# A change to a kernel

A Trainium2 kernel in Tile. Each change is traced through the code before it is run; then its result is given, and at the end why.

## The inputs

From the reference program:

~~~python
D_MODEL = 1024
BATCH = 1
SEQ = 1024
DEPTH = 2
N_MIXERS = 3
EXPAND = 2
D_INNER = EXPAND * D_MODEL
GLA_HEADS = 4
GLA_DK = D_MODEL // GLA_HEADS
GLA_DV = D_INNER // GLA_HEADS
GLA_RANK = 16
GLA_GATE_NORM = 16.0
GLA_CHUNK = 64
DSA_HEADS = 16
DSA_HEAD_DIM = D_INNER // DSA_HEADS
IDX_HEADS = 8
IDX_DIM = 64
TOPK_MAX = 256
Q_BLOCK = 128
ATTN_SCALE = DSA_HEAD_DIM ** -0.5
INDEX_SCALE = (IDX_HEADS ** -0.5) * (IDX_DIM ** -0.5)
CONV_WIDTH = 31
ROPE_THETA = 500000.0
DSA_ROT_DIM = DSA_HEAD_DIM // 4
IDX_ROT_DIM = IDX_DIM // 4
PLE_DIM = 256
ALPHA = (2 * DEPTH) ** 0.25
BETA = (8 * DEPTH) ** -0.25
NORM_EPS = 1e-5
GLA_IN = 2 * GLA_HEADS * GLA_DK + 2 * D_INNER + GLA_RANK
DSA_IN = 2 * D_INNER + 2 * DSA_HEAD_DIM + IDX_HEADS * IDX_DIM + IDX_DIM + IDX_HEADS
CONV_IN = 3 * D_INNER
kernel_name = 'hybrid_gla_dsa_conformer_deepnorm'
_drawn_inputs = setup_inputs
def setup_inputs(seed: int = 0) -> dict:
    key = jax.random.key(seed)
    ks = jax.random.split(key, 24)
    n_gla = len(range(0, DEPTH, N_MIXERS))
    n_dsa = len(range(1, DEPTH, N_MIXERS))
    n_conv = len(range(2, DEPTH, N_MIXERS))
    def normal(k, shape, scale):
        return jax.random.normal(k, shape, jnp.float32) * scale
    x = normal(ks[0], (BATCH, SEQ, D_MODEL), 1.0)
    p = normal(ks[1], (DEPTH, BATCH, SEQ, PLE_DIM), 1.0)
    offsets = jax.random.randint(ks[2], (BATCH, 1), 0, 1024, dtype=jnp.int32)
    positions = offsets + jnp.arange(SEQ, dtype=jnp.int32)[None, :]
    return {
        'x': x,
        'p': p,
        'positions': positions,
        'gla_w_in': normal(ks[3], (n_gla, D_MODEL, GLA_IN), D_MODEL ** -0.5),
        'gla_w_a2': normal(ks[4], (n_gla, GLA_RANK, GLA_HEADS * GLA_DK), GLA_RANK ** -0.5),
        'gla_b_a': normal(ks[5], (n_gla, GLA_HEADS * GLA_DK), 0.1),
        'gla_gn_g': 1.0 + normal(ks[6], (n_gla, D_INNER), 0.02),
        'gla_w_out': normal(ks[7], (n_gla, D_INNER, D_MODEL), BETA * D_INNER ** -0.5),
        'dsa_w_in': normal(ks[8], (n_dsa, D_MODEL, DSA_IN), D_MODEL ** -0.5),
        'dsa_w_out': normal(ks[9], (n_dsa, D_INNER, D_MODEL), BETA * D_INNER ** -0.5),
        'conv_w_in': normal(ks[10], (n_conv, D_MODEL, CONV_IN), D_MODEL ** -0.5),
        'conv_dw_w': normal(ks[11], (n_conv, CONV_WIDTH, D_INNER), CONV_WIDTH ** -0.5),
        'conv_dw_b': normal(ks[12], (n_conv, D_INNER), 0.02),
        'conv_ln_g': 1.0 + normal(ks[13], (n_conv, D_INNER), 0.02),
        'conv_ln_b': normal(ks[14], (n_conv, D_INNER), 0.02),
        'conv_w_out': normal(ks[15], (n_conv, D_INNER, D_MODEL), BETA * D_INNER ** -0.5),
        'ln_g': 1.0 + normal(ks[16], (DEPTH, D_MODEL), 0.02),
        'ln_b': normal(ks[17], (DEPTH, D_MODEL), 0.02),
        'ple_w': normal(ks[18], (DEPTH, PLE_DIM, D_MODEL), 0.5 * PLE_DIM ** -0.5),
        'ple_gate_w': normal(ks[19], (DEPTH, D_MODEL, D_MODEL), D_MODEL ** -0.5),
    }
def setup_inputs(seed=0):
    import zlib
    import numpy as np
    out = dict(_drawn_inputs(seed))
    spreads = {}
    factors = {'gla_w_a2': 2.724, 'gla_b_a': 6.041, 'gla_gn_g': 8.0}
    for name, (base, spread) in spreads.items():
        noise = np.random.default_rng([zlib.crc32(name.encode()), seed]).standard_normal(out[name].shape)
        drawn = base * np.exp(spread * noise) if base else spread * noise
        out[name] = __import__('jax').numpy.asarray(drawn.astype(out[name].dtype))
    for name, factor in factors.items():
        out[name] = (out[name] * factor).astype(out[name].dtype)
    return out
~~~

## The kernel

This version passes the check below. Parts that the changes do not touch are left out, as marked.

~~~python
import heapq
import math
from contextlib import ExitStack
from itertools import cycle
import concourse.bass as bass
import concourse.tile as tile
from concourse import mybir
from concourse._compat import with_exitstack
F32 = mybir.dt.float32
F32R = mybir.dt.float32r
BF16 = mybir.dt.bfloat16
F16 = mybir.dt.float16
# ... lines 13 to 15 left out
OP = mybir.AluOpType
PSUM = bass.MemoryType.PSUM
D = 1024
L = 1024
NH = 2
HT = 512
NK = 8
GH = 4
# ... lines 24 to 40 left out
class Flow:
    def __init__(self, nc):
        self.pe = nc.tensor
        self.now, self.n, self.heap, self.pacers = 0.0, 0, [], []
    def mm(self, out, lhsT, rhs, start, stop):
        n = out.shape[-1] if len(out.shape) == 2 else math.prod(out.shape[1:])
        slow = lhsT.dtype != BF16 and (lhsT.dtype == F32 or n < 256)
        self.pe.matmul(out, lhsT, rhs, start=start, stop=stop)
        self.now += n * (4 if slow else 1) / 2400.0
    def transpose(self, out, in_, ident):
        self.pe.transpose(out, in_, ident)
        self.now += 0.109
    def at(self, t, fn):
        heapq.heappush(self.heap, (t, self.n, fn))
        self.n += 1
    def after(self, dt, fn):
        self.at(self.now + dt, fn)
    def chain(self, *steps):
        (_, first), rest = steps[0], steps[1:]
        first()
        if rest:
            self.after(rest[0][0], lambda: self.chain((0, rest[0][1]), *rest[1:]))
    def req(self, *have):
        if not all(have):
            raise NotReady
    def ordered(self, steps):
        count = [0]
        def wrap(i, f):
            def g():
                self.req(count[0] == i)
                f()
                count[0] += 1
            return g
        return [wrap(i, f) for i, f in enumerate(steps)]
    def one(self, late):
        t, _, fn = heapq.heappop(self.heap)
# ... lines 77 to 92 left out
    def need(self, have):
        late = []
        while not have():
            if self.one(late):
                self.put_back(late)
                late = []
        self.put_back(late)
# ... lines 100 to 106 left out
    def run(self, *gens):
        for g in gens:
            for _ in g:
                self.pace()
class Weights:
    def __init__(self, nc, pool, seq):
        self.nc, self.pool, self.seq = nc, pool, seq
        self.nd = self.ns = self.nu = self.part = 0
        self.due = 0.0
        self.staged, self.parts = {}, {}
# ... lines 117 to 119 left out
    def step(self):
# ... lines 121 to 123 left out
        if i == 0:
            self.loads(n + 1)
            self.parts[n] = tuple(self.pool.tile([128, 1024], F32R, tag=t, name=t, bufs=4) for t in ("whi", "wlo"))
        st = self.staged[n]
        hi, lo = self.parts[n]
# ... lines 129 to 141 left out
            st = self.pool.tile([128, 1024], F32, tag="wst", name="wst", bufs=2)
# ... lines 143 to 151 left out
class Background:
# ... lines 153 to 156 left out
    def pace(self, now):
        if self.gen is not None and now >= self.due:
            self.due = max(self.due, now - 2.0) + self.gap
# ... lines 160 to 169 left out
def trunk_kernel(ctx, tc, x_tok, x_T, p_T, pos, freq, g_q, g_k, g_v, g_z, g_a, g_a2, g_ba, g_gn, g_o,
                 d_q, d_k, d_v, d_z, d_qi, d_ki, d_o, ln_gb, ple_c, gate_c, out):
    nc = tc.nc
    act, dve, pool = nc.scalar, nc.vector, nc.gpsimd
    fl = Flow(nc)
    mm, after, chain = fl.mm, fl.after, fl.chain
    cp = ctx.enter_context(tc.tile_pool(name="cp", bufs=1))
    wp = ctx.enter_context(tc.tile_pool(name="wp", bufs=1))
    xp = ctx.enter_context(tc.tile_pool(name="xp", bufs=1))
    dp = ctx.enter_context(tc.tile_pool(name="dp", bufs=1, space=bass.MemoryType.DRAM))
    ctx.enter_context(tc.manual_schedule())
    def open_pool(stack, name, **kw):
        return stack.enter_context(tc.tile_pool(name=name, bufs=1, reuse_waits="tile", **kw))
    layer0 = ExitStack()
    lp = open_pool(layer0, "lp")
    pp = open_pool(layer0, "pp", space=PSUM)
    seq = []
    def out_keys(w, g):
        return [(("o", g, ch, c), w[g, ch, c]) for ch in range(2) for c in range(2)]
# ... lines 189 to 196 left out
    for half in range(NH):
        for h in range(GH):
            seq += [(("v", h, c), g_v[h, c]) for c in range(4)]
            if h == 0:
                seq += z_keys(0)
            seq += [(("q", 2 * h + d), g_q[2 * h + d]) for d in range(2)]
            seq += [(("k", 2 * h + d), g_k[2 * h + d]) for d in range(2)]
            seq += out_keys(g_o, h - 1) if h else []
            if h < GH - 1:
                seq += z_keys(h + 1)
# ... lines 207 to 229 stand in the diff
    fl.pacers += [W.pace, bg.pace]
    negs = cp.tile([128, 128], F32, name="negs")
    iota = negs.bitcast(I32)
    pool.iota(iota, pattern=[[1, 128]], base=0, channel_multiplier=-1)
    ident = cp.tile([128, 128], F32, name="ident")
    dve.tensor_scalar(ident, iota, 0.0, None, op0=OP.is_equal)
    cmask = cp.tile([128, 128], U8, name="cmask")
    dve.tensor_scalar(cmask, iota, 0.0, None, op0=OP.is_ge)
# ... lines 238 to 245 stand in the diff
    pool.iota(kflip, pattern=[[128, 8]], base=-254, channel_multiplier=1, allow_small_or_imprecise_dtypes=True)
    ba = cp.tile([128, 8], F32, name="ba")
    gn = cp.tile([128, 16], F32, name="gn")
    lngb = cp.tile([128, 2, 2, 8], F32, name="lngb")
    fq = cp.tile([128, 4], F32, name="fq")
    Afs = []
    for i in range(2):
        t = lp.tile([128, 128], F32, name=f"Af{i}")
        pool.memset(t, 0.0)
        Afs.append(t)
    wa2f = lp.tile([128, 256], F32, name="wa2f")
# ... lines 257 to 263 stand in the diff
    rope_s = dp.tile([4, 128, L], F32, name="rope_s")
    kv_s = dp.tile([6, 128, HT], F32, name="kv_s")
    sc_s = dp.tile([3, 128, L], F32, name="sc_s")
    psum = [pp, 3]
    def pbank():
        return psum[0].tile([128, 512], F32, tag="pb", name="pb", bufs=psum[1])
    def lo_part(lo, src, hi):
        dve.tensor_sub(lo, src, hi.bitcast(F32))
    def split(hi, lo, src, done=None):
        def second():
            lo_part(lo, src, hi)
            if done:
# ... lines 276 to 282 stand in the diff
        def put(self, k, src, alloc=None):
            xh, xl = alloc(k) if alloc else (x_tile(), x_tile())
            def done():
                self.t[k] = xh, xl
            split(xh, xl, src, done)
        def __getitem__(self, k):
            fl.need(lambda: self.t[k] is not None)
            return self.t[k]
    def fm_block(key, X, evac):
        hi, lo = W.take(key)
        ps = pbank()
        n = 0
        for k in range(NK):
            xh, xl = X[k]
            ks = slice(k * 128, k * 128 + 128)
            for l, r in ((hi, xh), (hi, xl), (lo, xh)):
                mm(ps, l[:, ks], r, n == 0, n == 23)
# ... lines 300 to 304 left out
    def narrow(w, n, t):
        st = wp.tile([128, NK, 16], F32, tag="wsm", name="wsm")
# ... lines 307 to 309 left out
        def fill():
            act.activation(t8[:, :, 0:n], st[:, :, :n], AF.Copy)
# ... lines 312 to 314 left out
    def narrow_mm(X, w8):
        ps = pbank()
        i = 0
        for k in range(NK):
            for r in X[k]:
                mm(ps, w8[:, k, :], r, i == 0, i == 15)
# ... lines 321 to 332 left out
    def a_phase(X, wah):
        ps = narrow_mm(X, wah)
        A = t2k("ah", F32R, 4)
# ... lines 336 to 361 left out
            def f():
                act.activation(ta[:, d], ta[:, d], AF.Exp, scale=-1.0)
                act.activation(ta[:, d], ta[:, d], AF.Ln, bias=1.0)
            return f
        def scan(d):
            def f():
                for c in range(4):
                    cs = slice(c * 128, c * 128 + 128)
                    dve.tensor_tensor_scan(m[:, d, cs], m[:, d, cs], ta[:, d, cs], 0.0,
                                           op0=OP.add, op1=OP.subtract)
# ... lines 372 to 392 left out
    def v_phase(u, X):
        h = u["h"]
        banks = [pbank(), pbank()] + [pp.tile([128, 512], F32, tag="U", name="U", bufs=2) for _ in range(2)]
        for c in range(4):
            hi, lo = W.take(("v", h, c))
            for t in range(4):
                ts = slice(t * 128, t * 128 + 128)
                for kk in range(2):
                    xh, xl = X[2 * c + kk]
                    ws = slice(kk * 512, kk * 512 + 512)
                    first, last = c == 0 and kk == 0, c == 3 and kk == 1
# ... lines 404 to 407 left out
                if c == 3:
                    vh, vl = t2k("v", F32R), t2k("v", F32R)
                    def done(vh=vh, vl=vl, t=t):
                        u["v"][t] = vh, vl
                    split(vh, vl, banks[t], done)
    def qk_phase(u, X):
        h = u["h"]
        qh = lp.tile([128, 2, HT], F32R, tag="qh", name="qh")
        ql = lp.tile([128, 2, HT], F32R, tag="ql", name="ql")
        def ev_q(d):
            def f(ps):
                fl.need(lambda: "q" in u)
                q = u["q"][:, d]
                def done():
                    if d:
                        u["qhl"] = qh, ql
                chain((0, lambda: dve.scalar_tensor_tensor(q, ps, 1.0 / 16.0, q, op0=OP.mult, op1=OP.mult)),
                      (0.9, lambda: split(qh[:, d], ql[:, d], q, done)))
            return f
        def ev_k(d):
            def f(ps):
                dve.tensor_mul(u["k"][:, d], ps, u["k"][:, d])
# ... lines 430 to 434 left out
    def z_phase(u, X):
        h = u["h"]
        zt = lp.tile([128, 4, HT], F32, tag="z", name="z", bufs=2)
        for b in range(4):
            def ev(ps, b=b):
# ... lines 440 to 446 left out
    def core_steps(u):
        h, half = u["h"], u["half"]
        fl.need(lambda: "qhl" in u and "D" in u)
        q, k, Dt, v = u["q"], u["k"], u["D"], u["v"]
        qh, ql = u["qhl"]
        u["ss"] = cp.tile([128, 4], F32, tag="ss", name="ss", bufs=2)
        u["rs"] = cp.tile([128, 4], F32, tag="rs", name="rs", bufs=2)
        st = {}
# ... lines 455 to 458 left out
        def make_S(c):
            parts = [[lp.tile([128, 512], F32R, tag=f"S{n}{d}", name="S") for n in "hl"] for d in range(2)]
# ... lines 461 to 463 left out
                def f():
                    dve.scalar_tensor_tensor(parts[d][1], R[h][:, d], Dt[:, d, c:c + 1], parts[d][0].bitcast(F32),
                                             op0=OP.mult, op1=OP.subtract)
                    if d:
                        st["S", c] = parts
                        st["made", c] = True
                return f
            chain((0, high(0)), (0.6, high(1)), (0.5, low(0)), (0.6, low(1)))
        def s1(c):
            def f():
# ... lines 474 to 476 left out
                tr = pp.tile([128, 3, 128], F32, tag="tr", name="tr")
# ... lines 478 to 502 left out
            def f():
                if not makes_state(c):
                    return
                fl.req(("kt", c) in st, v[c] is not None, not has_state(c) or ("made", c) in st)
                kh, kl = st.pop(("kt", c))
                vh, vl = v[c]
                for d in range(2):
                    ps = pp.tile([128, 512], F32, tag="U", name="U", bufs=2)
                    mm(ps, kh[:, d], vh, True, False)
                    mm(ps, kh[:, d], vl, False, False)
                    mm(ps, kl[:, d], vh, False, True)
                    if has_state(c):
                        dve.scalar_tensor_tensor(R[h][:, d], R[h][:, d], Dt[:, d, c:c + 1], ps,
                                                 op0=OP.mult, op1=OP.add)
                    else:
                        dve.tensor_copy(R[h][:, d], ps)
            return f
        def s3(c):
            def f():
                cs = slice(c * 128, c * 128 + 128)
                fl.req(("A", c) in st, v[c] is not None, not has_state(c) or ("S", c) in st)
                Ah, Al = st.pop(("A", c))
                vh, vl = v[c]
                ps = pp.tile([128, 512], F32, tag="o", name="o")
                ops = [(Ah, vh), (Al, vh), (Ah, vl)]
                if has_state(c):
                    for d, (sh, sl) in enumerate(st.pop(("S", c))):
                        ops += [(qh[:, d, cs], sh), (ql[:, d, cs], sh), (qh[:, d, cs], sl)]
                for i, (l, r) in enumerate(ops):
                    mm(ps, l, r, i == 0, i == len(ops) - 1)
                ot = lp.tile([128, 512], F32, tag="ot", name="ot", bufs=2)
                dve.tensor_copy(ot, ps)
                junk = lp.tile([128, 512], BF16, tag="junk", name="junk")
                act.activation(junk, ps, AF.Square, accum_out=u["ss"][:, c:c + 1])
                st["o", c] = ot
                u["late"] = c == 3
                if c < 3:
                    after(0.3, lambda: make_S(c + 1))
            return f
        def s4(c):
            def f():
                cs = slice(c * 128, c * 128 + 128)
                fl.req(("o", c) in st, "z" in u, h == 0 or u["prev"].get("out", 0) > c)
                ot = st.pop(("o", c))
                ps = pp.tile([128, 4, 128], F32, tag="oT", name="oT")
                for b in range(4):
                    fl.transpose(ps[:, b], ot[:, b * 128:b * 128 + 128], ident)
                uf = lp.tile([128, 4, 128], F32, tag="uf", name="uf", bufs=2)
                uh, ul = t2k("u", F32R), t2k("u", F32R)
                def done():
                    rc = slice(c, c + 1)
                    pool.tensor_scalar(u["rs"][:, rc], u["ss"][:, rc], 1.0 / 512.0, EPS, op0=OP.mult, op1=OP.add)
                    pool.tensor_tensor(u["rs"][:, rc], u["rs"][:, rc], mhalf[:, rc], op=OP.pow)
                    u["u"][c] = uh, ul
                chain((0, lambda: dve.tensor_mul(uf, ps, u["z"][:, :, cs])),
                      (0.8, lambda: split(uh, ul, uf.rearrange("p b t -> p (b t)"), done)))
# ... lines 559 to 561 left out
    def accumulate(parts, U, y, ch, rs=None, norm=None):
        nb = 2 * len(parts)
        for t in range(4):
            ps = pbank()
            n = 0
            for b in range(nb):
                uh, ul = U(t, b)
# ... lines 569 to 583 left out
    def out_phase(u, y, norm=None):
# ... lines 585 to 587 left out
        for ch in range(2):
# ... lines 589 to 593 left out
    def load_p(layer, half, alloc):
        P = []
        for k in range(2):
            st = xp.tile([128, HT], F32, tag="xst", name="xst", bufs=2)
            nc.sync.dma_start(st, p_T[layer, k, :, half * HT:half * HT + HT])
            ph, pl = alloc(), alloc()
            after(3.0, lambda ph=ph, pl=pl, st=st: split(ph, pl, st))
            P.append((ph, pl))
        return P
# ... lines 603 to 611 left out
            def stats():
                for c in range(2):
                    dve.bn_stats(st8[:, t, c], y[:, t, c * 512:c * 512 + 512])
                dve.bn_aggr(mv[:, t], st8[:, t])
                power()
# ... lines 617 to 622 left out
    def tail(layer, Pt, y, y_done, final, tp, xps, x_alloc, tmp, turned=None):
        ple = [tp.tile([128, 4, HT], F32, tag="z", name="ple", bufs=2) for _ in range(2)]
        X1 = [None] * NK
        X = XT()
# ... lines 627 to 635 left out
        for c in range(2):
            hi, lo = W.take(("p", layer, c))
            for b in range(4):
                ps = pbank()
                n = 0
                for k in range(2):
                    ph, pl = Pt[k]
# ... lines 643 to 660 left out
        for b in range(NK):
            def ev(ps, b=b):
                sg = tmp()
                def gated():
                    dve.tensor_mul(sg, sg, ple[b // 4][:, b % 4])
                    dve.tensor_add(X1[b], X1[b], sg)
# ... lines 667 to 700 left out
    def rope(x, c, s, swap, tmp, then):
        ab = []
        def first():
# ... lines 704 to 708 left out
        def second():
            dve.tensor_add(x, *ab)
        chain((0, lambda: None), (0.8, first), (1.6, second), (0.7, then))
    def small_head(half, X, f32t, alloc, qalloc, tmp, spsum, kih, kil, res):
# ... lines 713 to 730 left out
        def weights():
            pt = spsum()
# ... lines 733 to 751 left out
    def small_kv(half, X, f32t, alloc, tmp, spsum, kh, kl, vh, vl, res):
        hs = slice(half * HT, half * HT + HT)
        ch, sh = alloc(F32), alloc(F32)
# ... lines 755 to 757 left out
        def ev_k(ps):
            def done():
                res["k"] = True
# ... lines 761 to 763 left out
        def ev_v(ps):
            def turn():
                pt = spsum()
                for t in range(4):
                    fl.transpose(pt[:, t * 128:t * 128 + 128], vf[:, t * 128:t * 128 + 128], ident)
                def done():
                    res["v"] = True
# ... lines 771 to 784 left out
            def f():
                fl.req(res["q"][i] is not None, "w" in res, "ki" in res)
                e2 = max(e, 256)
                ps = ipsum()
                q = res["q"][i][:, t * 128:t * 128 + 128]
                mm(ps[:, :e2], q, kih[:, a:a + e2], True, False)
                mm(ps[:, :e2], q, kil[:, a:a + e2], False, True)
                r = rtile()
                w = res["w"][:, t, i:i + 1]
                d = sc[:, a:a + e]
                def add():
                    if i == 0:
                        dve.tensor_scalar(d, r[:, :e], w, None, op0=OP.mult)
                    else:
                        dve.scalar_tensor_tensor(d, r[:, :e], w, d, op0=OP.mult, op1=OP.add)
                    if i == 7 and a + e == n:
                        dve.copy_predicated(sc[:, n - 128:], fmask, negs)
                chain((0, lambda: act.activation(r[:, :e], ps[:, :e], AF.Relu)), (0.8, add))
            return f
        return fl.ordered([step(i, a, e) for i in range(8) for a, e in cuts(n)])
    def topk_steps(Ts, scs, sp, junk, tmp, on_act=()):
# ... lines 806 to 864 left out
        for j in range(nt):
# ... lines 866 to 870 left out
            dve.tensor_scalar(rem[:, j:j + 1], cnt[:, j:j + 1], -1.0, float(TOPK), op0=OP.mult, op1=OP.add)
# ... lines 872 to 877 left out
            dve.scalar_tensor_tensor(c, c, rem[:, j:j + 1], e, op0=OP.is_le, op1=OP.mult)
# ... lines 879 to 881 left out
            dve.tensor_scalar(bias_t[Ts[j]], c, -1.0, HIDE, op0=OP.add, op1=OP.mult)
            yield
    def causal_bias(T):
        n = 128 * T
        if n:
            pool.memset(bias_t[T][:, :n], 0.0)
        dve.tensor_scalar(bias_t[T][:, n:n + 128], fmask, -HIDE, None, op0=OP.mult)
    def spread(steps, start, length):
        for i, f in enumerate(steps):
            fl.at(start + length * (i + 0.5) / len(steps), f)
    B = 512 * 24 / 2400.0
    ups = lambda: pp.tile([128, 512], F32, tag="U", name="U", bufs=2)
    def start_half(half):
        X = XT()
        units = [{"half": half, "h": h, "last": half == NH - 1, "v": [None] * 4, "u": [None] * 4} for h in range(GH)]
        X.y = xp.tile([128, 4, D], F32, tag="y", name="y")
# ... lines 898 to 901 left out
        def feed():
# ... lines 903 to 907 left out
                load(k, 2)
            if half == 0:
                nc.sync.dma_start(ba, g_ba)
# ... lines 911 to 916 stand in the diff
                if k == 2:
                    wah = narrow(g_a, 16, lp.tile([128, 1024], F32R, tag="e2", name="wah"))
                    g_load(0)
            g_split(units[0])
            units[0]["wah"] = wah()
            yield
        return X, units, feed()
    def feed_by(feeder, start, gap):
        due = [start]
        def feed_more(now):
            if now >= due[0]:
                due[0] = now + gap
# ... lines 929 to 932 left out
        fl.pacers.append(feed_more)
    for half in range(NH):
        hs = slice(half * HT, half * HT + HT)
        if half == 0:
            X, units, feeder = start_half(0)
# ... lines 938 to 941 left out
        else:
            X, units, feeder = nxt
        y = X.y
        def load_y(y=y, half=half):
            nc.sync.dma_start(y, x_tok[half * HT:(half + 1) * HT, :].rearrange("(t p) d -> p t d", p=128))
            for t in range(4):
                pool.tensor_scalar(y[:, t], y[:, t], ALPHA, 0.0, op0=OP.mult, op1=OP.add)
        if half == 0:
            for T in range(2):
                causal_bias(T)
        for h, u in enumerate(units):
            if h == 0:
                fl.run(v_phase(u, X))
                for _ in feeder:
# ... lines 956 to 959 left out
                def first_z():
                    zp = z_phase(u, X)
                    for i, _ in enumerate(zp):
# ... lines 963 to 974 left out
            bulk, n = [], 0
# ... lines 976 to 987 left out
            if h == GH - 1:
                Pt = load_p(0, half, lambda: t2k("ah", F32R, 4))
            else:
                fl.need(lambda: u.get("late"))
        norm, y_done = norm_steps(y, lp)
# ... lines 993 to 995 left out
        def gate_x(k):
            if k < 4:
                return t2k("u", F32R), t2k("u", F32R)
            if k < 6:
                return tuple(lp.tile([128, 512], F32R, tag=f"S{n}{k - 4}", name="S") for n in "hl")
            if k == 6:
                gate_x.q = [lp.tile([128, 2, HT], F32R, tag=t, name=t) for t in ("qh", "ql")]
            return tuple(t[:, k - 6] for t in gate_x.q)
        X = XT()
        def final(b, t, X=X, hs=hs):
            nc.sync.dma_start(x2s[b, :, hs], t)
            X.put(b, t)
        fl.run(tail(0, Pt, y, y_done, final, lp, ups, gate_x,
                    lambda: lp.tile([128, HT], F32, tag="uf", name="sg", bufs=2)))
        if half == 0:
            alloc = lambda dt=F32R: t2k("v", dt)
            zz = [lp.tile([128, 4, HT], F32, tag="z", name="zz", bufs=2) for _ in range(2)]
            zi = iter([zz[i // 4][:, i % 4] for i in range(8)])
            f32t = lambda: next(zi)
            tmp = lambda: lp.tile([128, HT], F32, tag="uf", name="rt", bufs=2)
            res = {}
            kih, kil = alloc(), alloc()
            fl.run(small_head(0, X, f32t, alloc, lambda: t2k("u", F32R), tmp, ups, kih, kil, res))
            kh, kl, vh, vl = alloc(), alloc(), alloc(), alloc()
            tags = cycle((("U", 2), ("o", 1), ("U", 2), ("oT", 1)))
            def ipsum():
                tag, bufs = next(tags)
                return pp.tile([128, 512], F32, tag=tag, name="ix", bufs=bufs)
            scs = [sc0[:, 0:384], sc0[:, 384:896]]
            rt = lambda: lp.tile([128, HT], F32, tag="ot", name="rl", bufs=2)
            steps = [f for T in (2, 3) for f in index_steps(T, scs[T - 2], res, kih, kil, ipsum, rt)]
            spread(steps, fl.now + 1.5, 2 * B + 4.5)
            nxt = start_half(1)
            next(nxt[2])
            def kv():
                for i, _ in enumerate(small_kv(0, X, f32t, alloc, tmp, ups, kh, kl, vh, vl, res)):
                    if i == 8:
                        feed_by(nxt[2], fl.now + 0.7, 1.2)
                    yield
            fl.run(kv())
            fl.drain()
            for i, t in enumerate((kih, kil, kh, kl, vh, vl)):
                nc.sync.dma_start(kv_s[i], t.bitcast(F32))
            bg.set(topk_steps([2, 3], scs, cp, lambda: lp.tile([128, 512], BF16, tag="tkj", name="tkj"),
                              lambda: lp.tile([128, HT], F16, tag="tk", name="tk", bufs=2)), 3.0)
        else:
            fl.drain()
    layer0.close()
# ... lines 1044 to 1050 stand in the diff
    vT = [l1.tile([128, 8, 128], F32R, name=f"vT{i}") for i in range(2)]
    tabs = [l1.tile([32, HT], F32, name=f"tab{i}") for i in range(2)]
    scp = ExitStack()
# ... lines 1054 to 1060 stand in the diff
    tmp2 = lambda: small_tile("rt")
# ... lines 1062 to 1069 stand in the diff
            rope(qf[0:32], tabs[0], tabs[1], swap_h, tmp2, lambda: split(qh, ql, qf, done))
        yield from fm_block(("dq", h), X, ev)
    def dz_phase(st, h, X):
        def ev(ps):
            fl.need(lambda: h < 3 or ("u", h - 3) in st)
            z = small_tile("z", F32, 3)
            def gate():
                dve.scalar_tensor_tensor(z, z, 1.0, ps, op0=OP.add, op1=OP.mult)
                st["z", h] = z
            chain((0, lambda: act.activation(z, ps, AF.Tanh, scale=0.5)), (0.7, gate))
        yield from fm_block(("dz", h), X, ev)
    def load_x2(X, y, half):
        for i in range(2):
            nc.sync.dma_start(tabs[i], rope_s[i, 0:32, half * HT:(half + 1) * HT])
        def load(k):
            st = xp.tile([128, HT], F32, tag="xst", name="xst", bufs=2)
            nc.sync.dma_start(st, x2s[k, :, half * HT:(half + 1) * HT])
            return st
        X.y = y()
        st = load(0)
# ... lines 1090 to 1095 left out
            yield
    def by_token(y, k, st):
        ps = pbank()
        for t in range(4):
# ... lines 1100 to 1120 stand in the diff
                    ps = spsum()
                    for i, (l, r) in enumerate(((qh, kT[0]), (qh, kT[1]), (ql, kT[0]))):
                        mm(ps[:, :e2], l[:, ts_], r[:, a:a + e2], i == 0, i == 2)
                    dve.tensor_tensor_reduce(P[:, a:a + e], ps[:, :e], bias_t[T][:, a:a + e], op0=OP.add, op1=OP.min,
                                             scale=-ATTN_SCALE, scalar=lim, accum_out=mx)
                    lim = mx
# ... lines 1127 to 1190 stand in the diff
            h = 2 * js[0] + b
            fl.need(lambda: ("u", h) in st)
            return tuple(x[:, t * 128:t * 128 + 128] for x in st["uhl", h])
        yield from accumulate(parts, U, y, ch, None, norm)
        if ch:
            st["out"] = 2 * js[-1] + 2
    def gate_tiles(tp):
# ... lines 1198 to 1207 stand in the diff
    f32t = lambda: ip.tile([128, HT], F32, tag="zf", name="zf", bufs=3)
    kI = [ip.tile([128, L], F32R, name=f"kI{i}") for i in range(2)]
    for i in range(2):
        nc.sync.dma_start(kI[i][:, 0:HT].bitcast(F32), kv_s[i])
    nb = slice(HT, L)
    res, st = {}, {}
    fl.run(small_head(1, X, f32t, alloc, lambda: ip.tile([128, HT], F32R, tag="u", name="qi", bufs=8), tmp2,
                      spsum, kI[0][:, nb], kI[1][:, nb], res))
# ... lines 1216 to 1219 left out
    steps = [f for T in range(4, 8) for f in index_steps(T, scs[T - 4], res, kI[0], kI[1], spsum, rt)]
    spread(steps, fl.now + 2.0, 50.0)
    v0, v1 = (vT[i][:, 4:].rearrange("p t d -> p (t d)") for i in range(2))
    fl.run(small_kv(1, X, f32t, alloc, tmp2, spsum, kT[0][:, nb], kT[1][:, nb], v0, v1, res))
    X = XT()
    for _ in load_x2(X, lambda: xp.tile([128, 4, D], F32, tag="y", name="y"), 0):
# ... lines 1226 to 1232 stand in the diff
        hs = slice(half * HT, half * HT + HT)
        atp = ExitStack()
        ap = open_pool(atp, "at")
        if half == 0:
# ... lines 1237 to 1272 stand in the diff
        tlp = ExitStack()
        tp = open_pool(tlp, "tl")
        turned = []
        gx = gate_tiles(tp)
        tail_gen = tail(1, Pt, y, y_done, lambda b, t, hs=hs: nc.sync.dma_start(out[b * 128:(b + 1) * 128, hs], t),
                        tp, spsum, lambda k: (next(gx), next(gx)), tmp1, turned)
        if half == 0:
            X = XT()
            feeder = load_x2(X, lambda: xp.tile([128, 4, D], F32, tag="y", name="y"), 1)
            due = [fl.now + 8.0]
            def feed_more(now):
                if now >= due[0] and turned:
                    due[0] = now + 1.6
# ... lines 1286 to 1289 left out
            fl.pacers.append(feed_more)
        fl.run(tail_gen)
        fl.drain()
        if half == 0:
            for _ in feeder:
# ... lines 1295 to 1301 left out
def _layout(i):
# ... lines 1303 to 1306 left out
    r["x_T"] = i["x"][0].T.reshape(NK, 128, L)
# ... lines 1308 to 1313 left out
    r["g_ba"] = i["gla_b_a"][0].reshape(8, 128).T
    r["g_gn"] = i["gla_gn_g"][0].reshape(16, 128).T
# ... lines 1316 to 1354 left out
~~~

## The check

Each version is built for the chip and then run in the instruction-level simulator with its race detector on. The run must end, and the outputs must be finite and agree with the reference within bounds. A version can fail by a data race, a semaphore race, a deadlock, NaN or inf, wrong values, a read of memory that it has not written, or a refusal by the build. The simulator fills memory that was never written with NaN and refuses most reads of bytes that still belong to an earlier tile. Tile gives a tile its slot at its first write; tiles of one tag take their slots in the order in which the code first writes them, while other ready work may be reordered; a deadlock over slots is found when the kernel is built.

## Change 1, to the kernel above

~~~diff
--- before.py
+++ after.py
@@ -207,23 +207,33 @@
         seq += out_keys(g_o, GH - 1)
         seq += tail_keys(0)
         seq += small_keys()
-    def slot_outs(h):
-        g = h // 4 - 1
-        return [((2 * g, 2 * g + 1), h % 4)] if h >= 4 and h % 4 < 2 else []
-    last_outs = [((6, 7), ch) for ch in range(2)]
-    def do_keys(outs):
-        return [(("do", j, ch), d_o[j // 2, ch, j % 2]) for js, ch in outs for j in js]
-    dq = lambda h: (("dq", h), d_q[h])
-    dz = lambda h: (("dz", h), d_z[h])
+    def slots(half):
+        yield [("z", 1)] if half == 0 else [("z", 0), ("q", 1), ("z", 1)]
+        for h in range(16):
+            units = [("q", h + 2)] if h < 14 else []
+            if h < 12:
+                units.append(("z", h + 2))
+            elif h > 13:
+                units.append(("z", h))
+            g = h // 4 - 1
+            if g >= 0 and h % 4 == 0:
+                units.append(("o", (2 * g, 2 * g + 1), 0))
+            elif g >= 0 and h % 4 == 1:
+                units.insert(0, ("o", (2 * g, 2 * g + 1), 1))
+            elif h > 13:
+                units.append(("o", (6,), h - 14))
+            yield units
+    def first_units(half):
+        return [("q", 0), ("z", 0), ("q", 1)] if half == 0 else [("q", 0)]
+    last_outs = [("o", (7,), ch) for ch in range(2)]
+    def unit_keys(u):
+        if u[0] == "o":
+            return [(("do", j, u[2]), d_o[j // 2, u[2], j % 2]) for j in u[1]]
+        return [(("d" + u[0], u[1]), (d_q if u[0] == "q" else d_z)[u[1]])]
     for half in range(NH):
-        seq += [dq(0), dz(0), dq(1)]
-        for h in range(16):
-            if h + 2 < 16:
-                seq.append(dq(h + 2))
-            if h + 1 < 16:
-                seq.append(dz(h + 1))
-            seq += do_keys(slot_outs(h))
-        seq += do_keys(last_outs)
+        for units in (first_units(half), *slots(half), last_outs):
+            for u in units:
+                seq += unit_keys(u)
         seq += tail_keys(1)
     W = Weights(nc, wp, seq)
     bg = Background()
@@ -238,8 +248,6 @@
     fmask = cp.tile([128, 128], U8, name="fmask")
     dve.tensor_scalar(fmask, iota, 0.0, None, op0=OP.is_gt)
     pool.memset(negs, NEG)
-    zeros = cp.tile([128, 128], BF16, name="zeros")
-    pool.memset(zeros, 0.0)
     mhalf = cp.tile([128, 4], F32, name="mhalf")
     dve.memset(mhalf, -0.5)
     kflip = cp.tile([128, 8], F32, name="kflip")
@@ -257,7 +265,7 @@
     pool.memset(wa2f, 0.0)
     R = [lp.tile([128, 2, 512], F32, name=f"R{h}") for h in range(GH)]
     carry = cp.tile([128, GH, 2], F32, name="carry")
-    cp.tile([128, 88], F32, name="pad")
+    cp.tile([128, 24], F32, name="pad")
     sc0 = lp.tile([128, 896], F32, name="sc0")
     bias_t = {T: cp.tile([128, 128 * T + 128], BF16, name=f"bias{T}") for T in range(4)}
     x2s = dp.tile([NK, 128, L], F32, name="x2s")
@@ -276,7 +284,7 @@
                 done()
         chain((0, lambda: act.activation(hi, src, AF.Copy)), (0.9, second))
     def x_tile():
-        return xp.tile([128, HT], F32R, tag="x", name="x", bufs=18)
+        return xp.tile([128, HT], F32R, tag="x", name="x", bufs=16)
     class XT:
         def __init__(self):
             self.t = [None] * NK
@@ -911,6 +919,8 @@
                 nc.sync.dma_start(gn, g_gn)
                 nc.sync.dma_start(lngb, ln_gb)
                 nc.sync.dma_start(fq, freq)
+            else:
+                yield
             for k in range(NK):
                 X.put(k, raw[:, k])
                 yield
@@ -1044,7 +1054,7 @@
     ctx1 = ctx.enter_context(ExitStack())
     l1 = open_pool(ctx1, "l1")
     pp = open_pool(ctx1, "pp1", space=PSUM)
-    psum[:] = [pp, 2]
+    psum[:] = [pp, 3]
     for T in range(4, 8):
         bias_t[T] = l1.tile([128, 128 * T + 128], BF16, name=f"bias{T}")
     kT = [l1.tile([128, L], F32R, name=f"kT{i}") for i in range(2)]
@@ -1054,7 +1064,7 @@
     sp = open_pool(scp, "sc")
     scs = [sp.tile([128, 128 * T + 128], F32, name=f"sc{T}") for T in range(4, 8)]
     def spsum():
-        return pp.tile([128, 512], F32, tag="S", name="S", bufs=3)
+        return pp.tile([128, 512], F32, tag="S", name="S", bufs=4)
     def small_tile(tag, dt=F32, bufs=2):
         return l1.tile([128, HT], dt, tag=tag, name=tag, bufs=bufs)
     tmp1 = lambda: small_tile("uf")
@@ -1062,8 +1072,8 @@
     def q_phase(st, h, X):
         def ev(ps):
             qf = small_tile("qf")
-            fl.need(lambda: h < 3 or st.get(("A", h - 3)) == 3)
-            qh, ql = small_tile("q", F32R, 6), small_tile("q", F32R, 6)
+            fl.need(lambda: h < 2 or st.get(("A", h - 2)) == 3)
+            qh, ql = small_tile("q", F32R, 4), small_tile("q", F32R, 4)
             def done():
                 st["q", h] = qh, ql
             act.activation(qf, ps, AF.Copy)
@@ -1100,21 +1110,24 @@
             fl.transpose(ps[:, t * 128:t * 128 + 128], st[:, t * 128:t * 128 + 128], ident)
         act.activation(y[:, :, k * 128:k * 128 + 128], ps.rearrange("p (t c) -> p t c", c=128), AF.Copy,
                        scale=ALPHA)
-    def attend(st, h, half, ap):
-        stats = lambda n: ap.tile([128, 1], F32, tag="st" + n, name="st" + n, bufs=8)
+    def attend(st, h, half, ap, sq, turn_at):
+        base = 4 * half
+        groups = [[(j, max(0, min(j - base, 2)))] for j in range(base + 2)] + [[(base + 2, 2), (base + 3, 2)]]
+        G, nb = len(groups), half + 1
         def get(*keys):
             fl.req(*(k in st for k in keys))
             return [st[k] for k in keys]
         def A(t):
             def f():
-                T = 4 * half + t
+                T = base + t
                 n = 128 * T + 128
                 (qh, ql), = get(("q", h))
-                fl.req(h < 2 or st["tr"] >= (h - 1) * len(trs))
+                fl.req(h == 0 or ("D", h - 1, t) in st)
                 st["A", h] = t
                 ts_ = slice(t * 128, t * 128 + 128)
-                P = ap.tile([128, n], F32, tag=f"P{t}", name="P", bufs=2)
-                mx, sm = stats("m"), stats("s")
+                P = ap.tile([128, n], F32, tag=f"P{t}", name="P")
+                ms = ap.tile([128, 2], F32, tag="ms", name="ms", bufs=8)
+                mx, sm = ms[:, 0:1], ms[:, 1:2]
                 lim = 3.0e38
                 for a, e in cuts(n):
                     e2 = max(e, 256)
@@ -1127,64 +1140,74 @@
                 def scaled():
                     dve.reciprocal(sm, sm)
                     pool.tensor_scalar(P, P, sm, 0.0, op0=OP.mult, op1=OP.add)
-                    st["P", h, t] = P
+                    st["P", h, t] = True
+                def turned():
+                    fl.req(("P", h, t) in st, st["x"] == nb * h)
+                    dve.transpose(sq.rearrange("p (j t r) -> p j t r", t=4, r=32)[:, :n // 32, t],
+                                  P.rearrange("p (j r) -> p j r", r=32))
+                    st["D", h, t] = True
                 chain((0, lambda: None),
                       (0.9, lambda: act.activation(P, P, AF.Exp, scale=-1.0, bias=mx, accum_out=sm)),
                       (0.7 + n / 1200.0, scaled))
+                fl.at(max(fl.now + 2.2 + n / 400.0, turn_at + n / 700.0 * t), turned)
             return f
-        base = 4 * half
-        groups = [[(j, max(0, min(j - base, 2)))] for j in range(base + 2)] + [[(base + 2, 2), (base + 3, 2)]]
-        def tr(g):
+        def move(i):
             def f():
-                Ps = get(*(("P", h, t) for t in range(4)))
-                fl.req(st["tr"] - st["pv"] < 3, st["tr"] - st["ev"] < 2)
-                st["tr"] += 1
-                pt = pp.tile([128, 4, 128], F32, tag="pt", name="pt", bufs=2)
-                n = 0
-                for j, t0 in groups[g]:
-                    for t in range(t0, 4):
-                        if j <= base + t:
-                            fl.transpose(pt[:, n], Ps[t][:, j * 128:j * 128 + 128], ident)
-                        else:
-                            mm(pt[:, n], zeros, zeros, True, True)
-                        n += 1
+                get(*(("D", h, t) for t in range(4)))
+                fl.req(st["x"] == nb * h + i, st["pv"] >= (h * G - (0 if i else G - 4) if half else (h - 1) * G))
+                PT = ap.tile([128, 4, HT], F32R, tag=f"PT{i}", name="PT", bufs=2 - half)
+                sq4 = sq.rearrange("p (j b c) -> p j b c", b=4, c=128)
+                for a in range(4):
+                    for b in range(4):
+                        nc.sync.dma_start(PT[32 * b:32 * b + 32, :, 128 * a:128 * a + 128].bitcast(F32),
+                                          sq4[32 * a:32 * a + 32, 4 * i:4 * i + 4, b])
+                st["x"] += 1
+                st["PT", h, i] = PT
+            return f
+        def parts(g):
+            def f():
+                (j, t0), n = groups[g][0], len(groups[g])
+                PT, = get(("PT", h, j // 4))
+                fl.req(st["sp"] - st["pv"] < 3)
+                st["sp"] += 1
+                lo = PT[:, j % 4:j % 4 + n].rearrange("p j (a c) -> p j a c", c=128)[:, :, :, 32 * t0:]
                 ph = ap.tile([128, HT], F32R, tag="ph", name="ph", bufs=3)
-                pl = ap.tile([128, HT], F32R, tag="pl", name="pl", bufs=3)
-                n *= 128
-                def done():
-                    st["PT", h, g] = ph, pl
-                    st["ev"] += 1
-                split(ph[:, :n], pl[:, :n], pt.rearrange("p t s -> p (t s)")[:, :n], done)
+                hi = ph[:, :n * (HT - 128 * t0)].rearrange("p (j a c) -> p j a c", j=n, a=4)
+                def second():
+                    (dve if half else pool).tensor_sub(lo, lo.bitcast(F32), hi.bitcast(F32))
+                    st["parts", h, g] = hi, lo
+                chain((0, lambda: act.activation(hi, lo.bitcast(F32), AF.Copy)), (0.8, second))
             return f
         def pv(g):
             first, last = g == 0, g == len(groups) - 1
             def f():
-                (ph, pl), *z = get(("PT", h, g), *([("z", h)] if last else []))
-                fl.req(h < 6 or st["out"] >= h - 5, not first or st.get("done", -1) == h - 1)
+                (ph, pl), *z = get(("parts", h, g), *([("z", h)] if last else []))
+                fl.req(not first or st.get("done", -1) == h - 1, not last or h < 5 or st["out"] >= h - 4)
                 st["pv"] += 1
                 if first:
                     st["o", h] = pp.tile([128, HT], F32, tag="o", name="o")
-                    st["uhl", h] = tuple(ap.tile([128, HT], F32R, tag="u", name="u", bufs=12)
-                                         for _ in range(2))
                 o = st["o", h]
-                c = 0
-                for j, t0 in groups[g]:
-                    n = 512 - 128 * t0
+                o3 = o.rearrange("p (a c) -> p a c", c=128)
+                for n, (j, t0) in enumerate(groups[g]):
                     for i, (l, r) in enumerate(((vT[0], ph), (vT[0], pl), (vT[1], ph))):
-                        mm(o[:, t0 * 128:], l[:, j], r[:, c:c + n], first and i == 0, j == base + 3 and i == 2)
-                    c += n
+                        mm(o3[:, :, 32 * t0:], l[:, j], r[:, n], first and i == 0, j == base + 3 and i == 2)
                 if last:
-                    uh, ul = st["uhl", h]
+                    uh, ul = st["uhl", h] = tuple(ap.tile([128, HT], F32R, tag="u", name="u", bufs=10)
+                                                  for _ in range(2))
                     uf = tmp1()
                     st["done"] = h
+                    by_tile = lambda x, a: x.rearrange("p (t a q) -> p t a q", t=4, a=4)[:, :, a]
+                    def gated():
+                        for a in range(4):
+                            dve.scalar_tensor_tensor(by_tile(uf, a), o3[:, a].rearrange("p (t q) -> p t q", t=4),
+                                                     0.5, by_tile(z[0], a), op0=OP.mult, op1=OP.mult)
                     def done():
                         st["u", h] = True
-                    chain((0, lambda: dve.scalar_tensor_tensor(uf, o, 0.5, z[0], op0=OP.mult, op1=OP.mult)),
-                          (0.8, lambda: split(uh, ul, uf, done)))
+                    chain((0, gated), (1.1, lambda: split(uh, ul, uf, done)))
             return f
-        trs = [tr(g) for g in range(len(groups))]
-        pvs = [pv(g) for g in range(len(groups))]
-        return [fl.ordered(x) for x in ([A(t) for t in range(4)], trs, pvs)]
+        n = range(len(groups))
+        return [fl.ordered(x) for x in ([A(t) for t in range(4)], [parts(g) for g in n], [pv(g) for g in n],
+                                     [move(i) for i in range(nb)])]
     def dsa_out(st, js, ch, y, norm=None):
         parts = [W.take(("do", j, ch)) for j in js]
         def U(t, b):
@@ -1198,10 +1221,8 @@
         for tag, bufs in (("z", 3), ("qf", 2), ("rt", 2)):
             for _ in range(bufs):
                 yield small_tile(tag, F32R, bufs)
-        for _ in range(2):
-            yield x_tile()
         while True:
-            yield tp.tile([128, HT], F32R, tag="gx", name="gx", bufs=7)
+            yield tp.tile([128, HT], F32R, tag="gx", name="gx", bufs=9)
     ixp = ExitStack()
     ip = open_pool(ixp, "ip")
     alloc = lambda dt=F32R: ip.tile([128, HT], dt, tag="v", name="v", bufs=4)
@@ -1226,7 +1247,11 @@
         fl.now += 0.5
         fl.pace()
     y = X.y
-    fl.run(q_phase(st, 0, X), dz_phase(st, 0, X), q_phase(st, 1, X))
+    def unit(u, norm=None):
+        if u[0] == "o":
+            return dsa_out(st, u[1], u[2], y, norm)
+        return (q_phase if u[0] == "q" else dz_phase)(st, u[1], X)
+    fl.run(*(unit(u) for u in first_units(0)))
     fl.drain()
     ixp.close()
     for half in range(NH):
@@ -1237,36 +1262,34 @@
             tk = lambda: sp.tile([128, L], F16, tag="tk", name="tk", bufs=2)
             bg.set(topk_steps([4, 5, 6, 7], scs, l1, tk, tk, on_act=(1, 2, 3)), 1.8)
         else:
-            fl.run(q_phase(st, 0, X), dz_phase(st, 0, X), q_phase(st, 1, X))
-        st["tr"] = st["ev"] = st["pv"] = st["out"] = 0
-        S = [attend(st, h, half, ap) for h in range(16)]
-        core = 11.2 if half else 4.7
-        start = fl.now
-        spread(S[0][0], start, 3.0)
-        start += 1.0
-        for h in range(16):
-            outs = slot_outs(h)
-            n = (h + 2 < 16) + (h + 1 < 16) + sum(len(js) for js, _ in outs)
-            dur = n * B + core
-            A_next = S[h + 1][0] if h + 1 < 16 else []
-            _, trs, pvs = S[h]
-            spread(A_next, start - (3.0 if h else 0.0), dur)
-            spread(trs, start, dur * 0.95)
-            spread(pvs, start + 4.5, dur * 0.95)
-            start += dur
-        for h in range(16):
-            bulk = []
-            if h + 2 < 16:
-                bulk.append(q_phase(st, h + 2, X))
-            if h + 1 < 16:
-                bulk.append(dz_phase(st, h + 1, X))
-            fl.run(*bulk)
-            for js, ch in slot_outs(h):
-                fl.run(dsa_out(st, js, ch, y))
-        Pt = load_p(1, half, lambda: small_tile("q", F32R, 6))
+            fl.run(*(unit(u) for u in first_units(1)))
+        sq = ap.tile([128, (4 * half + 4) * HT], F32, name="sq")
+        pool.memset(sq, 0.0)
+        st["x"] = st["sp"] = st["pv"] = st["out"] = 0
+        core = 8.6 if half else 3.6
+        plan = list(slots(half))
+        durs = [sum(len(u[1]) if u[0] == "o" else 1 for u in units) * B + (core if h >= 0 else core / 2)
+                for h, units in enumerate(plan, -1)]
+        starts = [fl.now + sum(durs[:i]) for i in range(len(durs))]
+        S = [attend(st, h, half, ap, sq, starts[h] + (8.8 if half else 7.0)) for h in range(16)]
+        for h, (start, dur) in enumerate(zip(starts, durs), -1):
+            if h >= 0:
+                _, parts, pvs, moves = S[h]
+                if half:
+                    fl.at(start - 4.0, moves[0])
+                    fl.at(start + 0.3, moves[1])
+                else:
+                    fl.at(start - 2.5, moves[0])
+                spread(parts, start + (8.0 if half else 5.5), dur - (8.4 if half else 6.5))
+                spread(pvs, start + (9.6 if half else 7.5), dur - (9.4 if half else 7.5))
+            if h < 15:
+                spread(S[h + 1][0], start + 0.8, dur - (11.0 if half else 7.3))
+        for units in plan:
+            fl.run(*(unit(u) for u in units))
+        Pt = load_p(1, half, lambda: small_tile("q", F32R, 4))
         norm, y_done = norm_steps(y, l1)
-        for js, ch in last_outs:
-            fl.run(dsa_out(st, js, ch, y, norm if ch else None))
+        for u in last_outs:
+            fl.run(unit(u, norm if u[2] else None))
         fl.drain()
         st.clear()
         atp.close()
~~~

### Trace

1. Hunks in order.
 - Weight order: `slots`, `first_units`, `last_outs` and `unit_keys` replace the old list.
 - `zeros` removed; `pad` 88 to 24 words; `x` bufs 18 to 16; one more `yield` in the half-1 feeder.
 - PSUM: `pb` 2 to 3, `S` 3 to 4, `pt` removed. Tag `q` 6 to 4, with its guard moved to `h - 2`.
 - `attend`: PE transposes replaced by `dve.transpose` into `sq`, DMAs into `PT{i}`, a hi/lo split in place, and permuted output columns. Tag `u` 12 to 10.
 - `gate_tiles`: two `x` tiles replaced by `gx` 9. The main loop is rescheduled through `unit`.

2. PSUM banks: `pb` 3 + `S` 4 + `o` 1 = 8. The old sum was 2+3+2+1 = 8. The only visible writer of `pt` was the removed `tr`. Closed.

3. Does the weight order equal the take order? Both sides iterate `first_units`, `slots`, `last_outs`, and `fl.run` takes its generators in turn. Coverage of q: 0, 1, then 2..15 from h=0..13. Coverage of z in half 0: 0, 1, then 2..13 from h=0..11, then 14 and 15; half 1 gets z0 and z1 in its first slot. Outs: (0,1) at h=4,5; (2,3) at 8,9; (4,5) at 12,13; (6) at 14,15; (7) last. Each j gets both ch. For `js=(6,)`, `U` gives heads 12 and 13. The left-out body of `accumulate` takes its block count from `nb = 2 * len(parts)`.

4. Layout. `sq` viewed as (j t r) has 16 blocks j in half 0 and 32 in half 1, and `n // 32` peaks at 512/32=16 and 1024/32=32. A 32x32 block transpose gives sq[32a+c, j', t, r] = P of query 128t+32a+r, key 32j'+c. `move` copies `sq4[32a:32a+32, 4i:4i+4, b]`, where j' = 4j+b, to PT[32b+c, j, 128a+32t+r]. So the PT partition is key 32b+c of block j, and the column is (a, t, r). Source and destination are both [32, 4, 128]. The partition step is in dim 0 only, as the Trainium skill's DMA rules demand.

5. Are the unwritten parts of `sq` read? Yes: tile t=0 of half 0 writes j' < 4, while the DMAs move all 16. `pool.memset(sq, 0.0)` fills them, and every head writes the same extents, so zeros stay. Key block base+3 with t=2 is multiplied as zero, which is the causal value. All 16 DMAs of a move cover 4 x 512 columns on all 128 partitions, so no PT byte is left unwritten.

6. `parts`: t0=0 gives [128,1,4,128], t0=1 gives c=96, and the last group gives [128,2,4,64], which is 512 columns of `ph`. `hi` has the same shape. `lo` becomes lo − hi in place after ACT has read it; Tile orders the two. Pool touches SBUF only. In `pv`, `o3[:, :, 32*t0:]` matches `r[:, n]`; the smallest is 4*64=256 columns. The first matmul covers all 512 columns with start. The last group has j=base+2 and base+3, with stop on the final one.

7. Output order: `o3[:, a]` as (t q) is [128,4,32], and `by_tile(uf, a)` picks column 128t+32a+q. z uses the same view. The permutation is undone. Only one tensor input is in PSUM.

8. Is `o` reused too early with one buffer? `gated` is step 0 of `chain`, so it is called before `pv` returns; the next head needs `done == h-1`. Closed.

9. Slots of P: one buffer per t. A(h,t) requires ("D", h-1, t), which is set after the transpose that reads P is issued. `ms` has 8 buffers, two heads of four, behind the same guard. Overwriting `sq` for head h requires `st["x"] == nb*h`, so all moves of h−1 are issued and Tile orders the write after those DMAs.

10. Slots of PT. Half 1 has G=7 and one buffer. Move 0 needs pv >= 7h−3, so groups 0..3 of h−1, the users of PT0, are issued. Move 1 needs 7h. Half 0: two buffers, needs 3(h−1). `ph`: sp−pv < 3 with 3 buffers. All match.

11. Tag `u`: 10 buffers, five heads. Head 5's last pv needs out >= 1, and out becomes 4 in slot 5's first unit, which needs heads 0..3 only. Head 9 needs 5 and gets 8 in slot 9. Head 13 needs 9 and gets 12. Head 15 needs 11. z(h+2) in slot h needs u(h−1): in slot 6, z8 needs u5, whose out condition is met by then. z14 needs u11, z15 needs u12. No circular need.

12. Tag `q`: 4 buffers, two heads; q(h) waits for A(h−2) == 3, and that step issues its matmuls before returning. Is `load_p` safe, whose four tiles take q14's and q15's slots? A(15) is spread over slot 14, and slot 15 adds about 18.8 (half 1) or 13.8 (half 0) before it. The split comes 3.0 later. Only a large slip of the schedule would break this.

13. Half 0, slot −1: duration 5.12+1.8=6.9, so `dur - 7.3` is negative and the A steps are queued in reverse. `ordered` raises NotReady for the later ones, as every step queued early does; they run once A(0) has.

14. `x` with 16 buffers holds exactly one XT. Layer 1's next XT is put after the last q and z matmuls of the half; `gate_tiles` no longer takes from it.

15. SBUF: change in half 0 of layer 1, in bytes: x −4096, zeros −256, pad −256, q −4096, P −5120, pl −6144, u −4096, stats about −256, sq +8192, PT +16384. Sum +256. Half 1: P −13312, sq +16384, PT +16384, also +256. The absolute total includes left-out tiles, so it cannot be formed. The growth is small but the kernel is clearly tight.

16. `dve.transpose` on fp32: the Trainium skill gives 32x32 blocks SBUF to SBUF and both dims here divide by 32. It does not say whether four-byte elements or a blockwise strided output are accepted.

17. `unit` reads `st`, `X` and `y` at call time, and the star expansion binds them before the tail replaces X. The extra `yield` only delays the first put; the feeder is drained at h == 0.

18. The forecast is a pass. The riskiest access is the refill of single-buffered `PT0`, closed by `pv >= h*G - (G-4)`. What remains is the 256-byte growth and the form of the transpose.

Verdict before the run: it passes the check (chance of passing: 75 in 100).

### Result

The version passed the check. It also gave the right result on a Trainium2 chip.

## Why change 1 passed

A near version deadlocked:

~~~text
DeadlockException: Deadlock detected!
Tile x_4386 (needed by I-4388, InstActivation from kernel.py::285) is waiting for a slot of tag 'x' (without tag= or offset=, a tile's tag is its name) of pool 'xp' (bufs=16); all of that tag's slots are held by x_3871, x_3872, x_3913, x_3914, x_3955, x_3956, x_3997, x_3998, x_4039, x_4040, x_4081, x_4082, x_4123, x_4124, x_4173, x_4174.
Tile ix_4459 (needed by I-4460, InstMatmult from kernel.py::48) is waiting for a slot of tag 'U' of pool 'pp' (bufs=2); all of that tag's slots are held by ix_4417, ix_4435.
[cut]
~~~

From that version to this one:

~~~diff
--- before.py
+++ after.py
@@ -920,4 +920,6 @@
                 nc.sync.dma_start(lngb, ln_gb)
                 nc.sync.dma_start(fq, freq)
+            else:
+                yield
             for k in range(NK):
                 X.put(k, raw[:, k])
@@ -1139,6 +1141,7 @@
                     dve.reciprocal(sm, sm)
                     pool.tensor_scalar(P, P, sm, 0.0, op0=OP.mult, op1=OP.add)
+                    st["P", h, t] = True
                 def turned():
-                    fl.req(st["x"] == nb * h)
+                    fl.req(("P", h, t) in st, st["x"] == nb * h)
                     dve.transpose(sq.rearrange("p (j t r) -> p j t r", t=4, r=32)[:, :n // 32, t],
                                   P.rearrange("p (j r) -> p j r", r=32))
~~~

The tightest place is the handover of `x` in layer 0. Eight hi/lo pairs fill all `bufs=16`, and after `nxt = start_half(1)` the line `next(nxt[2])` runs the new feeder to its first `yield` while `small_kv(0, X, ...)` has still to read the old X.

Without the `else: yield`, that call already reached `X.put(0, raw[:, 0])`, whose first step is `act.activation(hi, src, AF.Copy)`. The message shows this: x_4386, needed by an InstActivation, waits while 16 `x` tiles hold every slot. ix_4459 waits for a `U` slot held by two earlier `ix` tiles. The likely cycle, since the message is cut: the Copy blocks the ACT queue ahead of the `Relu` reads that free `U`. The index matmul then blocks the PE queue ahead of the `small_kv` matmuls that free `x`.

With the added `yield`, `next` stops before any put. The puts begin through `feed_by(nxt[2], fl.now + 0.7, 1.2)`, armed at `i == 8`. A three-matmul step of 512 columns advances the clock 0.64, so puts 1.2 apart likely trail the last reads; the yields of `small_kv` are left out. The rule comes from the message and from `tc.manual_schedule()`, which makes each engine issue in the written order (skill pages): a first write must not be queued on its engine ahead of the work that frees its slot or that leads to it.

The trace in hindsight. The forecast was right. The real risk was not closed, however. Step 14 recounts 16 buffers as one XT correctly but tests only layer 1's handover. Step 17 says the `yield` "only delays" the first put and never asks which reads of the old X that delay clears. The drain at h == 0 is beside the point.

The layout, group and slot counts of steps 3 to 11 recount correctly, as do both +256 sums of step 15. The pass settles that the build accepted the space and the fp32 `dve.transpose`, and the correct chip run settles its values there. Steps 12 and 14 leaned on schedule times or left-out lines.

To carry over. When a buffer count drops to exactly one generation of tiles under `tc.manual_schedule()`, find every early `next()` or pacer that writes the next generation, and check that no such write is queued ahead of the last reads that free its own slot or of the work that leads to them.
